# A change to a kernel

A Trainium2 kernel in Tile for eight cores. Each change is traced through the code before it is run; then its result is given, and at the end why.

## The inputs

From the reference program:

~~~python
D_MODEL = 1024
BATCH = 1
SEQ = 1024
DEPTH = 1
BRANCH_WIDTH = D_MODEL // 2
N_BRANCH = 3
HG_HEADS = 4
HG_HEAD_DIM = BRANCH_WIDTH // HG_HEADS
HG_CHUNK = 16
S5_GROUP_CH = 16
S5_GROUPS = BRANCH_WIDTH // S5_GROUP_CH
S5_STATE = 64
RG_BLOCKS = 4
RG_BLOCK_W = BRANCH_WIDTH // RG_BLOCKS
RG_CONV = 4
RG_C = 8.0
IN_COLS = 4 * BRANCH_WIDTH + BRANCH_WIDTH + 2 * BRANCH_WIDTH + N_BRANCH * D_MODEL
N_EXPERTS = 64
N_EXPERT_GROUPS = 8
TOPK_GROUPS = 4
TOP_K = 8
EXPERT_HIDDEN = D_MODEL // 4
ROUTED_SCALE = 2.5
MOE_BLOCK = 128
DN_ALPHA = (2 * DEPTH) ** 0.25
DN_BETA = (8 * DEPTH) ** -0.25
LN_EPS = 1e-5
RMS_EPS = 1e-6
kernel_name = 'hybrid_hgrn2_s5_rglru_moe_deepnorm'
~~~

The reference program's inputs, by name, type and shape, before any split over the cores:

~~~text
x: bfloat16 [1, 1024, 1024]
w_in: bfloat16 [1, 1024, 6656]
b_gate: bfloat16 [1, 3072]
hgrn_lb_logits: bfloat16 [1, 512]
hgrn_norm_w: bfloat16 [1, 512]
s5_a_re: bfloat16 [1, 32, 64]
s5_a_im: bfloat16 [1, 32, 64]
s5_b_re: bfloat16 [1, 32, 64, 16]
s5_b_im: bfloat16 [1, 32, 64, 16]
s5_c_re: bfloat16 [1, 32, 16, 64]
s5_c_im: bfloat16 [1, 32, 16, 64]
s5_d: bfloat16 [1, 512]
s5_log_dt: bfloat16 [1, 32]
s5_glu_w: bfloat16 [1, 512, 512]
s5_glu_b: bfloat16 [1, 512]
rg_conv_w: bfloat16 [1, 4, 512]
rg_conv_b: bfloat16 [1, 512]
rg_wa: bfloat16 [1, 4, 128, 128]
rg_ba: bfloat16 [1, 512]
rg_wx: bfloat16 [1, 4, 128, 128]
rg_bx: bfloat16 [1, 512]
rg_lambda: bfloat16 [1, 512]
w_branch: bfloat16 [1, 3, 512, 1024]
w_out: bfloat16 [1, 1024, 1024]
ln1_g: bfloat16 [1, 1024]
ln1_b: bfloat16 [1, 1024]
router_w: bfloat16 [1, 1024, 64]
router_bias: bfloat16 [1, 64]
exp_w1: bfloat16 [1, 64, 1024, 256]
exp_w3: bfloat16 [1, 64, 1024, 256]
exp_w2: bfloat16 [1, 64, 256, 1024]
sh_w1: bfloat16 [1, 1024, 256]
sh_w3: bfloat16 [1, 1024, 256]
sh_w2: bfloat16 [1, 256, 1024]
ln2_g: bfloat16 [1, 1024]
ln2_b: bfloat16 [1, 1024]
~~~

## The kernel

This version passes the check below. Parts that the changes do not touch are left out, as marked.

~~~python
import contextlib
import functools
import ml_dtypes
import numpy as np
from concourse import bass, mybir
from concourse.kernels.custom_comms.mesh import (
    tile_mesh_allgather_device,
    tile_mesh_alltoall_device,
    tile_mesh_reducescatter_device,
)
BF = mybir.dt.bfloat16
F32 = mybir.dt.float32
U32 = mybir.dt.uint32
U16 = mybir.dt.uint16
AF = mybir.ActivationFunctionType
ALU = mybir.AluOpType
AX = mybir.AxisListType
GROUPS = [list(range(8))]
C8 = ("core_a", "core_b", "hbm")
C4 = ("core_a", "core_b")
ALPHA = 2.0 ** 0.25
LN_EPS = 1e-5
RMS_EPS = 1e-6
CAP = 192
HC = CAP // 2
NT = 16
def input_shard_spec():
    return {
        "b_gate": (None, C8),
        "hgrn_norm_w": (None, C4),
# ... lines 31 to 49 left out
def _consts(nc):
# ... lines 51 to 55 left out
    dup = (s % 64 == t % 64).astype(np.float32)
    iota = np.broadcast_to(np.arange(CAP, dtype=np.float32), (128, CAP))
    lev = np.zeros((128, 8, 128), np.float32)
    lev[:, 0] = s == t
    for i in range(7):
        m = 1 << i
        lev[:, 1 + i] = (s // (2 * m) == t // (2 * m)) & (s % (2 * m) < m) & (t % (2 * m) >= m)
    cb = np.concatenate([ident, upper, ones, dup, iota, lev.reshape(128, -1)], axis=1)
    mult = np.concatenate([np.arange(9), 8.0 * np.arange(128)]).astype(np.float32)
    cf = np.concatenate(
# ... lines 66 to 69 left out
        ],
        axis=1,
    ).astype(np.float32)
    parity = np.repeat((np.arange(8) % 2)[:, None], 128, axis=1).astype(np.float32)
    return (
        nc.inline_tensor(cb.astype(ml_dtypes.bfloat16), name="c_mats"),
        nc.inline_tensor(cf, name="c_rows"),
# ... lines 77 to 80 left out
def kernel(tc, ins, outs):
    nc = tc.nc
    out = outs[0]
    V, S, T, G = nc.vector, nc.scalar, nc.tensor, nc.gpsimd
# ... lines 85 to 89 left out
    x1_all = nc.dram_tensor("x1_all", [1024, 1024], BF)
    partial = [nc.dram_tensor("partial%d" % i, [1152, 1024], BF) for i in range(2)]
    acc_of = [0, 1, 0, 1, 0, 1, 1, 1]
    with contextlib.ExitStack() as es:
        const = es.enter_context(tc.tile_pool(name="const", bufs=1))
        wbig = es.enter_context(tc.tile_pool(name="wbig", bufs=3))
        psum = es.enter_context(tc.tile_pool(name="psum", bufs=8, space=bass.MemoryType.PSUM))
        def ps(shape, dt=F32, name="ps"):
            return psum.tile(shape, dt, name=name, tag="ps")
        def bc(ap, shape):
            return ap.broadcast_to(shape)
        bra = contextlib.ExitStack()
        wa = bra.enter_context(tc.tile_pool(name="wa", bufs=1))
        wk = bra.enter_context(tc.tile_pool(name="wk", bufs=1))
        wk2 = bra.enter_context(tc.tile_pool(name="wk2", bufs=2))
        wks = bra.enter_context(tc.tile_pool(name="wks", bufs=6))
        wk3 = bra.enter_context(tc.tile_pool(name="wk3", bufs=3))
        win = ins["w_in"][0].rearrange("(k p) c -> p k c", p=128)
        xT = wa.tile([128, 8, 1024], BF, name="xT", offset=0)
        wq = wa.tile([128, 8, 512], BF, name="wq", offset=16384)
        wsx = wa.tile([128, 8, 192], BF, name="wsx", offset=24576)
        wxr = wa.tile([128, 8, 128], BF, name="wxr", offset=27648)
        wga = wa.tile([128, 8, 384], BF, name="wga", offset=29696)
        cm = const.tile([128, ncb], BF, name="cm")
        nc.sync.dma_start(out=cm[:], in_=cmats[:, :])
        xn = wa.tile([128, 8, 1024], BF, name="xn", offset=36864)
        def load_x(i):
            nc.sync.dma_start(out=xn[:, 2 * i : 2 * i + 2, :], in_=ins["x"][0, i * 256 : (i + 1) * 256, :].rearrange("(t p) c -> p t c", p=128))
        def load_q(j, c0):
            nc.sync.dma_start(out=wq[:, :, j * 128 : (j + 1) * 128], in_=win[:, :, bass.ds((pid_s // 2) * 128 + c0, 128)])
# ... lines 120 to 132 left out
        s5b = wk.tile([128, 2, 2, 16], BF, name="s5b")
        s5ab = wk.tile([128, 2, 3], BF, name="s5ab")
# ... lines 135 to 141 left out
        cf = const.tile([128, ncf], F32, name="cf")
        G.dma_start(out=cf[:], in_=crows[:, :])
# ... lines 144 to 146 left out
        dupm = cm[:, 384:512]
        iota = cm[:, 512 : 512 + CAP]
        levi = cm[:, 512 + CAP :].bitcast(U16).rearrange("p (l t) -> p l t", l=8)
        mult = cf[:, 0:137]
# ... lines 151 to 154 left out
        s5c = wk.tile([64, 2, 64], BF, name="s5c")
        for ri, n in enumerate(("s5_c_re", "s5_c_im")):
            G.dma_start(out=s5c[:, ri, :], in_=ins[n][0].rearrange("g c p -> (g c) p"))
        pv = wk.tile([128, 10], BF, name="pv")
# ... lines 159 to 161 left out
        S.dma_start(out=pv[:, 5:6], in_=ins["rg_conv_b"][0].unsqueeze(1))
        S.dma_start(out=pv[:, 6:10], in_=ins["rg_conv_w"][0].rearrange("k c -> c k"))
        wax = wk.tile([128, 2, 64], BF, name="wax")
        S.dma_start(out=wax[:, 0, :], in_=ins["rg_wa"][0, 0])
        S.dma_start(out=wax[:, 1, :], in_=ins["rg_wx"][0, 0])
        thsel = const.tile([128, 1], F32, name="thsel")
        nc.sync.dma_start(out=thsel[:], in_=cpar[bass.ds(pid_s, 1), :].rearrange("o p -> p o"))
        bgl = const.tile([128, 7], BF, name="bgl")
        G.dma_start(out=bgl[:, 4:7], in_=ins["b_gate"][0].rearrange("(m p) -> p m", p=128))
        G.dma_start(out=bgl[:, 0:4], in_=ins["s5_glu_b"][0].rearrange("(m p) -> p m", p=128))
        G.dma_start(out=pv[:, 4:5], in_=ins["hgrn_norm_w"][0].unsqueeze(1))
        xtok = const.tile([128, 1024], BF, name="xtok")
        G.dma_start(out=xtok[0:64, :], in_=ins["x"][0, bass.ds(pid_g * 64, 64), :])
        G.dma_start(out=xtok[64:128, :], in_=ins["x"][0, bass.ds(pid_g * 64 + 512, 64), :])
        rbias = const.tile([128, 64], BF, name="rbias")
        wr = const.tile([128, 8, 64], BF, name="wr")
        zero = const.tile([128, 1024], BF, name="zero")
        V.memset(zero[:], 0.0)
        def big(pool=None):
            return (pool or wbig).tile([128, 6144], BF, name="wbig", tag="wbig")
        def kview(ap, k):
            return ap.rearrange("p (k c) -> p k c", k=k)
        wbr = []
        for b in range(2):
            t = big()
            G.tensor_copy(out=kview(t[:], 2)[0:1, :, 0], in_=pv[0:1, 4:6])
            wbr += [t[:, i * 1024 : (i + 1) * 1024] for i in range(6)]
            for i in range(2):
                c0 = b * 6 + i * 3
                nc.sync.dma_start(out=kview(t[:, i * 3072 : (i + 1) * 3072], 3), in_=ins["w_branch"][0].rearrange("b (k p) c -> p (b k) c", p=128)[:, c0 : c0 + 3, :])
        t = big()
        G.tensor_copy(out=t[0:1, 0:2049:2048], in_=pv[0:1, 4:6])
        G.tensor_copy(out=wr[0:1, 0, 0:2], in_=pv[0:1, 4:6])
        G.tensor_copy(out=rbias[0:1, 0:2], in_=pv[0:1, 4:6])
# ... lines 196 to 201 left out
        for pt_ in partial:
            nc.sync.dma_start(out=pt_[:, :].rearrange("(r p) c -> p r c", p=128), in_=bc(zero[:].unsqueeze(1), [128, 9, 1024]))
        sched = contextlib.ExitStack()
        ET = mybir.EngineType
        sched.enter_context(tc.manual_schedule(engines={ET.Activation, ET.DVE, ET.PE, ET.Pool}))
        S.preload_act_table_set("natural_log_exp_and_others")
        for i in range(8):
# ... lines 209 to 211 left out
            if i % 2 == 0:
                V.tensor_copy(out=xT[:, :, i * 128 : (i + 1) * 128], in_=xp0[:])
            else:
                S.copy(out=xT[:, :, i * 128 : (i + 1) * 128], in_=xp0[:])
        MAGIC = 12582912.0
        TWO_PI = 6.2831845
        def rnd(dst, src):
            V.tensor_scalar(out=dst, in0=src, scalar1=MAGIC, scalar2=-MAGIC, op0=ALU.add, op1=ALU.add)
        def small(shape, name):
            return wk.tile(shape, F32, name=name)
        def stile(name):
            return wks.tile([128, 512], F32, name=name, tag="s")
        def wtile(name):
            return wk.tile([128, 512], F32, name=name)
        are, aim, dt_ = small([128, 2], "are"), small([128, 2], "aim"), small([128, 2], "dt_")
        V.tensor_copy(out=are[:], in_=s5ab[:, :, 0])
        V.tensor_copy(out=aim[:], in_=s5ab[:, :, 1])
        S.activation(out=dt_[:], in_=s5ab[:, :, 2], func=AF.Exp)
        xr_, cyc = small([128, 2], "xr_"), small([128, 2], "cyc")
        V.tensor_mul(out=xr_[:], in0=are[:], in1=dt_[:])
        V.tensor_mul(out=cyc[:], in0=aim[:], in1=dt_[:])
        V.tensor_scalar(out=cyc[:], in0=cyc[:], scalar1=1.0 / (2.0 * np.pi), scalar2=None, op0=ALU.mult)
        rt = small([128, 2], "rt")
        rnd(rt[:], cyc[:])
        V.tensor_sub(out=cyc[:], in0=cyc[:], in1=rt[:])
# ... lines 237 to 241 left out
        def proj(lhs, t0, n, name):
            p = ps([lhs.shape[2], n], F32, name)
            for k in range(8):
                T.matmul(p[:], lhsT=lhs[:, k, :], rhs=xT[:, k, t0 if not isinstance(t0, int) else slice(t0, t0 + n)], start=k == 0, stop=k == 7)
            return p
        def logsig(p, name):
            e, l, f = stile(name + "e"), stile(name + "l"), stile(name + "f")
            V.tensor_scalar(out=e[:], in0=p[:], scalar1=-1.0, scalar2=43.0, op0=ALU.mult, op1=ALU.min)
            S.activation(out=e[:], in_=e[:], func=AF.Exp)
            S.activation(out=l[:], in_=e[:], func=AF.Ln, bias=1.0)
            S.activation(out=f[:], in_=l[:], func=AF.Exp, scale=-1.0)
            return e, l, f
        def cumulated(e, l, f, name):
            b = wk.tile([128, 513], F32, name=name + "b")
            G.memset(b[:, 0:1], 0.0)
            V.tensor_tensor_scan(out=b[:, 1:513], data0=l[:], data1=l[:], initial=0.0, op0=ALU.add, op1=ALU.bypass)
            k = wk.tile([128, 512], BF, name=name + "k")
            V.tensor_mul(out=k[:], in0=e[:], in1=f[:])
            return k, b
        bxp = wa.tile([128, 2, 2, 8, 128], BF, name="bxp", offset=36864)
        cxp = wa.tile([128, 2, 2, 9, 128], BF, name="cxp", offset=45056)
# ... lines 263 to 268 left out
        V.tensor_sub(out=ph[:], in0=ph[:], in1=rr_[:])
        V.tensor_scalar(out=ph2[:], in0=ph[:], scalar1=0.25, scalar2=None, op0=ALU.add)
        rnd(rr_[:], ph2[:])
        V.tensor_sub(out=ph2[:], in0=ph2[:], in1=rr_[:])
# ... lines 273 to 276 left out
        xrp = wk.tile([128, 1027], BF, name="xrp")
        G.memset(xrp[:, 0:3], 0.0)
        for h in range(2):
            px = proj(wxr, h * 512, 512, "px")
            S.copy(out=xrp[:, 3 + h * 512 : 3 + (h + 1) * 512], in_=px[:])
        u5 = wk.tile([128, 512], BF, name="u5")
        gxg = wk.tile([128, 512], BF, name="gxg")
        gxr = wk.tile([128, 512], BF, name="gxr")
# ... lines 285 to 289 left out
        pvf = wk.tile([128, 10], F32, name="pvf")
        G.tensor_copy(out=pvf[:, 5:10], in_=pv[:, 5:10])
        dg = wk.tile([128, 4, 128], BF, name="dg")
# ... lines 293 to 295 left out
        T.matmul(pvp[:], lhsT=dupm, rhs=pv[:, 0:4], start=True, stop=True)
        S.copy(out=pvf[:, 0:4], in_=pvp[:])
        normw, convb, s5d = pvf[:, 4:5], pvf[:, 5:6], pvf[:, 3:4]
        lam = pvf[:, 2:3]
        c4 = wk.tile([128, 4], F32, name="c4")
        S.activation(out=c4[:, 0:1], in_=lam, func=AF.Abs)
        S.activation(out=c4[:, 0:1], in_=c4[:, 0:1], func=AF.Exp, scale=-1.0)
        S.activation(out=c4[:, 0:1], in_=c4[:, 0:1], func=AF.Ln, bias=1.0)
        selm = wk.tile([128, 64], BF, name="selm")
        G.tensor_sub(out=selm[:], in0=ident[:, 64:128], in1=ident[:, 0:64])
        bah = wk.tile([128, 2], F32, name="bah")
        G.tensor_scalar(out=bah[:], in0=pvf[:, 0:2], scalar1=0.5, scalar2=None, op0=ALU.mult)
        G.tensor_scalar(out=c4[:, 1:2], in0=lam, scalar1=-1.0, scalar2=0.0, op0=ALU.mult, op1=ALU.max)
        G.tensor_add(out=c4[:, 2:3], in0=c4[:, 0:1], in1=c4[:, 1:2])
        G.tensor_scalar(out=c4[:, 3:4], in0=c4[:, 2:3], scalar1=-2.0, scalar2=None, op0=ALU.mult)
        c8 = wk.tile([128, 1], F32, name="c8")
        G.tensor_scalar(out=c8[:], in0=c4[:, 2:3], scalar1=-4.0, scalar2=None, op0=ALU.mult)
        tiny = wk.tile([128, 2], F32, name="tiny")
        G.memset(tiny[:, 0:1], 0.25e-18)
        G.memset(tiny[:, 1:2], 4.0 * RMS_EPS)
        G.tensor_scalar(out=pvf[:, 4:5], in0=pv[:, 4:5], scalar1=0.5, scalar2=None, op0=ALU.mult)
        bglh = const.tile([128, 7], F32, name="bglh")
        G.tensor_scalar(out=bglh[:], in0=bgl[:], scalar1=0.5, scalar2=None, op0=ALU.mult)
        scT = wk.tile([128, 4, 128], BF, name="scT")
        G.memset(scT[:], 0.0)
        V.scalar_tensor_tensor(out=selm[:], in0=selm[:], scalar=thsel[:, 0:1], in1=ident[:, 0:64], op0=ALU.mult, op1=ALU.add)
# ... lines 322 to 334 left out
        v0 = wk.tile([128, 4, 128], BF, name="v0")
        V.tensor_copy(out=v0[:], in_=v0p[:])
        S.preload_act_table_set("silu_and_others")
        snt, cst = small([128, 2, 137], "snt"), small([128, 2, 137], "cst")
        S.activation(out=snt[:], in_=ph[:], func=AF.Sin, scale=TWO_PI)
        S.activation(out=cst[:], in_=ph2[:], func=AF.Sin, scale=TWO_PI)
        hs, tx = small([128, 2], "hs"), small([128, 2], "tx")
        S.activation(out=hs[:], in_=cyc[:], func=AF.Sin, scale=TWO_PI / 2)
        S.activation(out=tx[:], in_=xr_[:], func=AF.Tanh, scale=0.5)
        dfs = [None]
        def level_diff(L):
            m = 1 << (L - 1)
            nb = 512 // (2 * m)
            bv = bb[:, 1:513].rearrange("p (n h m) -> p n h m", h=2, m=m)
            df = wk2.tile([128, 512], F32, name="df")
            dfv = df[:].rearrange("p (n h m) -> p n h m", h=2, m=m)
            ref = bv[:, :, 0, m - 1 : m]
            G.tensor_tensor(out=dfv[:, :, 0, :], in0=bc(ref, [128, nb, m]), in1=bv[:, :, 0, :], op=ALU.subtract)
            V.tensor_tensor(out=dfv[:, :, 1, :], in0=bv[:, :, 1, :], in1=bc(ref, [128, nb, m]), op=ALU.subtract)
            dfs.append(df)
        def level_exp(L):
            ee = wk.tile([128, 512], BF, name="ee%d" % L)
            S.activation(out=ee[:], in_=dfs[L][:], func=AF.Exp, scale=-1.0)
            ees.append(ee)
        ees = [None]
        level_diff(1)
# ... lines 361 to 365 left out
        vv = wk.tile([128, 4, 128], BF, name="vv")
        V.tensor_copy(out=vv[:], in_=vp[:])
        xc = wk.tile([128, 1024], BF, name="xc")
# ... lines 369 to 375 left out
        V.tensor_scalar(out=u0[:], in0=tx[:], scalar1=-1.0, scalar2=1.0, op0=ALU.mult, op1=ALU.add)
        V.tensor_mul(out=d_[:], in0=are[:], in1=are[:])
        V.reciprocal(out=u0[:], in_=u0[:])
        V.tensor_mul(out=ni[:], in0=mag[:, :, 1], in1=snt[:, :, 1])
        V.scalar_tensor_tensor(out=em[:], in0=tx[:], scalar=2.0, in1=u0[:], op0=ALU.mult, op1=ALU.mult)
        V.tensor_mul(out=u1[:], in0=hs[:], in1=hs[:])
        V.tensor_mul(out=nr[:], in0=em[:], in1=cst[:, :, 1])
        V.tensor_mul(out=u0[:], in0=aim[:], in1=aim[:])
        V.scalar_tensor_tensor(out=nr[:], in0=u1[:], scalar=-2.0, in1=nr[:], op0=ALU.mult, op1=ALU.add)
        V.tensor_add(out=d_[:], in0=d_[:], in1=u0[:])
        qr, qi, u2 = small([128, 2], "qr"), small([128, 2], "qi"), small([128, 2], "u2")
        V.tensor_mul(out=u2[:], in0=ni[:], in1=aim[:])
        V.reciprocal(out=d_[:], in_=d_[:])
        V.tensor_mul(out=qr[:], in0=nr[:], in1=are[:])
        V.tensor_mul(out=qi[:], in0=ni[:], in1=are[:])
        V.tensor_mul(out=u1[:], in0=nr[:], in1=aim[:])
        V.tensor_add(out=qr[:], in0=qr[:], in1=u2[:])
        V.tensor_sub(out=qi[:], in0=qi[:], in1=u1[:])
        V.tensor_mul(out=qr[:], in0=qr[:], in1=d_[:])
        V.tensor_mul(out=qi[:], in0=qi[:], in1=d_[:])
        pw = small([128, 2, 2, 9], "pw")
        V.tensor_mul(out=pw[:, :, 0, :], in0=mag[:], in1=cst[:, :, 0:9])
        V.tensor_mul(out=pw[:, :, 1, :], in0=mag[:], in1=snt[:, :, 0:9])
        def cmul(dre, dim_, ar, ai, br, bi, shape, neg_im=False):
            t0, t1 = wk2.tile(shape, F32, name="cm0"), wk2.tile(shape, F32, name="cm1")
            t2, t3 = wk2.tile(shape, F32, name="cm0"), wk2.tile(shape, F32, name="cm1")
            V.tensor_tensor(out=t0[:], in0=ar, in1=br, op=ALU.mult)
            V.tensor_tensor(out=t1[:], in0=ai, in1=bi, op=ALU.mult)
            V.tensor_tensor(out=t2[:], in0=ar, in1=bi, op=ALU.mult)
            V.tensor_tensor(out=t3[:], in0=ai, in1=br, op=ALU.mult)
            V.tensor_tensor(out=dre, in0=t0[:], in1=t1[:], op=ALU.subtract)
            if neg_im:
                V.scalar_tensor_tensor(out=dim_, in0=t2[:], scalar=-1.0, in1=t3[:], op0=ALU.mult, op1=ALU.subtract)
            else:
                V.tensor_tensor(out=dim_, in0=t2[:], in1=t3[:], op=ALU.add)
        bbar = small([128, 2, 2, 16], "bbar")
# ... lines 412 to 415 left out
        for j in range(2):
            tb = wk2.tile([128, 2, 8, 16], F32, name="tb")
# ... lines 418 to 420 left out
            tcx = wk2.tile([128, 2, 9, 16], F32, name="tcx")
# ... lines 422 to 439 left out
        S.activation(out=thr[:], in_=rps[:], func=AF.Tanh, bias=bah[:, 0:1], scale=0.5)
        S.activation(out=thi[:], in_=ips[:], func=AF.Tanh, bias=bah[:, 1:2], scale=0.5)
        uu = wa.tile([128, 512], F32, name="uu", offset=24576)
        ixc = wa.tile([128, 512], F32, name="ixc", offset=26624)
        S.activation(out=uu[:], in_=thr[:], func=AF.Tanh, bias=c4[:, 3:4], scale=c4[:, 3:4])
        V.scalar_tensor_tensor(out=ixc[:], in0=thi[:], scalar=1.0, in1=xcp[:], op0=ALU.add, op1=ALU.mult)
        qq = wk.tile([128, 512], BF, name="qq")
        gg = wk.tile([128, 512], BF, name="gg")
# ... lines 448 to 454 left out
        S.activation(out=ra[:], in_=thr[:], func=AF.Exp, bias=c8[:, 0:1], scale=c8[:, 0:1])
        level_exp(1)
        level_exp(2)
        gsend = wk.tile([128, 8, 3, 2, 64], BF, name="gsend")
        def gate_proj(th):
            for j in range(3):
                gp = proj(wga[:, :, j * 128 : (j + 1) * 128], th * 512, 512, "gp")
                S.activation(out=gsend[:, :, j, th, :], in_=gp[:].rearrange("p (s i) -> p s i", s=8), func=AF.Tanh, scale=0.5, bias=bglh[:, 4 + j : 5 + j])
        gate_proj(0)
        bt = wa.tile([128, 4, 8, 128], BF, name="bt", offset=54272)
        def bt_part(q, copy):
            pt = ps([128, 8, 128], BF, "btp")
            for k in range(8):
                T.transpose(pt[:, k, :], bxp[:, q // 2, q % 2, k, :], ident)
            copy(out=bt[:, q], in_=pt[:])
        for L in range(3, 8):
            level_diff(L)
            level_exp(L)
            if L > 3:
                bt_part(L - 4, S.copy if L == 5 else V.tensor_copy)
        b3 = bb[:, 1:513].rearrange("p (n t) -> p n t", n=4)
        dq = wk.tile([128, 4, 128], F32, name="dq")
        G.tensor_tensor(out=dq[:], in0=b3, in1=bc(bb[:, 0:512].rearrange("p (n t) -> p n t", n=4)[:, :, 0:1], [128, 4, 128]), op=ALU.subtract)
        S.activation(out=dq[:], in_=dq[:], func=AF.Exp, scale=-1.0)
        d0 = stile("d0")
        nl = wk.tile([128, 1], F32, name="nl")
        V.tensor_scalar(out=nl[:], in0=b0[:, 512:513], scalar1=-1.0, scalar2=None, op0=ALU.mult)
        S.activation(out=d0[:], in_=b0[:, 1:513], func=AF.Exp, bias=nl[:, 0:1])
# ... lines 483 to 486 left out
        k0d = wk.tile([128, 512], BF, name="k0d")
        G.tensor_mul(out=k0d[:], in0=k0[:], in1=d0[:])
        kd = wk.tile([128, 3, 128], BF, name="kd")
        G.tensor_tensor(out=kd[:], in0=dkv, in1=kk[:].rearrange("p (n t) -> p n t", n=4)[:, 0:3, :], op=ALU.mult)
        qi_ = wk.tile([128, 4, 128], BF, name="qi_")
# ... lines 492 to 495 left out
        kt = wk.tile([128, 8, 128], BF, name="kt")
# ... lines 497 to 501 left out
        def level_mul(L):
            if L == 0:
                qls[L], kls[L] = qq, kk
            elif L < 8:
                qls[L] = wk3.tile([128, 512], BF, name="ql")
                kls[L] = wk3.tile([128, 512], BF, name="kl")
                eng = G if L in (4, 5) else V
                eng.tensor_mul(out=qls[L][:], in0=ees[L][:], in1=qq[:])
                eng.tensor_mul(out=kls[L][:], in0=ees[L][:], in1=kk[:])
        def level_mm(L):
            sp = ps([128, 4, 128], F32, "sp")
            for c in range(4):
                T.matmul(sp[:, c, :], lhsT=kls[L][:, c * 128 : (c + 1) * 128], rhs=qls[L][:, c * 128 : (c + 1) * 128], start=True, stop=True)
            sps[L] = sp
# ... lines 516 to 531 left out
        k0t = wk.tile([128, 4, 128], BF, name="k0t")
        S.copy(out=k0t[:], in_=k0tp[:])
        ktp = ps([128, 3, 128], BF, "ktp")
        for c in range(3):
            T.transpose(ktp[:, c, :], kd[:, c, :], ident)
        ktt = wk.tile([128, 3, 128], BF, name="ktt")
        S.copy(out=ktt[:], in_=ktp[:])
        S.preload_act_table_set("gelu_apprx_tanh_and_others")
        S.activation(out=gxg[:], in_=gxr[:], func=AF.Gelu_apprx_tanh)
# ... lines 541 to 543 left out
        for h in range(2):
            sl = slice(h * 64, h * 64 + 64)
            buv = bup[h][:].rearrange("p (j r) n -> p j r n", j=2)
            tt = [wk2.tile([128, 2, 64], F32, name="cm%d" % (i % 2)) for i in range(4)]
# ... lines 548 to 557 left out
        h4 = wk.tile([128, 2, 2, 129], BF, name="h4")
        G.memset(h4[:, :, :, 0:1], 0.0)
        for ri, op, eng in ((0, ALU.subtract, V), (1, ALU.add, G)):
            hm = wk2.tile([128, 512], F32, name="df")
# ... lines 562 to 571 left out
        sst = wk.tile([128, 4, 128], F32, name="sst")
# ... lines 573 to 578 left out
        sbf = wk.tile([128, 4, 128], BF, name="sbf")
        S.copy(out=sbf[:], in_=sst[:])
        yps = [ps([128, 512], F32, "yp") for h in range(2)]
        yvs = [yps[h][:].rearrange("c (n j) -> c n j", j=8) for h in range(2)]
# ... lines 583 to 586 left out
        def y_part(h, js):
            sl = slice(h * 64, h * 64 + 64)
            for j in js:
                for q in range(4):
                    T.matmul(yvs[h][:, :, j], lhsT=cxp[:, q // 2, q % 2, j + 1, :], rhs=h4[:, q // 2, q % 2, sl], start=False, stop=(j == 7 and q == 3), skip_group_check=True)
        ybs = wk.tile([128, 8, 2, 64], BF, name="ybs")
        for L in range(8):
# ... lines 594 to 615 left out
        hls = wk.tile([64, 1], F32, name="hls")
        V.tensor_copy(out=hls[:], in_=hl[:])
        V.tensor_tensor_scan(out=hh[0:64, :], data0=ra[0:64, :], data1=sq[0:64, :], initial=hls[:, 0:1], op0=ALU.mult, op1=ALU.add)
        yc = wk.tile([128, 512], BF, name="yc")
        V.tensor_mul(out=yc[:], in0=hh[:], in1=gxg[:])
        osq = wk.tile([128, 512], BF, name="osq")
# ... lines 622 to 628 left out
        ycs = wk.tile([128, 8, 2, 64], BF, name="ycs")
        for h in range(2):
            sl = slice((1 - h) * 64, (1 - h) * 64 + 64)
            ycp = ps([128, 512], F32, "ycp")
            T.matmul(ycp[:], lhsT=dupm[sl, :], rhs=yc[sl, :], start=True, stop=True)
            S.copy(out=ycs[:, :, h, :], in_=ycp[:].rearrange("p (s i) -> p s i", s=8))
        V.tensor_mul(out=rs[:], in0=rs[:], in1=op_[:])
        ya = wk.tile([128, 512], BF, name="ya")
        V.scalar_tensor_tensor(out=ya[:], in0=rs[:], scalar=normw, in1=gg[:], op0=ALU.mult, op1=ALU.mult)
        gt = const.tile([128, 8, 384], BF, name="gt")
        rawc = const.tile([128, 8, 128], BF, name="rawc")
        rawb = const.tile([128, 8, 128], BF, name="rawb")
        yTa = const.tile([128, 8, 64], BF, name="yTa")
# ... lines 642 to 652 left out
        yTaf = yTa[:].rearrange("p (h t) i -> p h (t i)", t=2)
        sched.close()
        bra.close()
        lnp = es.enter_context(tc.tile_pool(name="lnp", bufs=1, reuse_waits="tile"))
        lnrow = lnp.tile([128, 4, 1024], BF, name="lnrow")
        for i, n in enumerate(("ln1_g", "ln1_b", "ln2_g", "ln2_b")):
            nc.sync.dma_start(out=lnrow[:, i, :], in_=ins[n][0].partition_broadcast(128))
        wbig2 = es.enter_context(tc.tile_pool(name="wbig2", bufs=6, reuse_waits="tile"))
        t = big(wbig2)
        wout += [t[:, i * 1024 : (i + 1) * 1024] for i in range(4)]
        nc.sync.dma_start(out=kview(t[:, 0:4096], 4), in_=ins["w_out"][0, 512:1024].rearrange("(k p) c -> p k c", p=128))
        sh2 = kview(t[:, 4096:6144], 2)
        nc.sync.dma_start(out=sh2, in_=ins["sh_w2"][0].rearrange("(k p) c -> p k c", p=128))
        srcs = (("exp_w1", 8), ("exp_w3", 8), ("exp_w2", 2))
        def load_piece(t, e, i, after=None, eng=None):
            if after is not None:
                eng(out=t[0:1, i * 2048 : i * 2048 + 1], in_=after)
            n, k = srcs[i]
            nc.sync.dma_start(out=kview(t[:, i * 2048 : (i + 1) * 2048], k), in_=ins[n][0, e].rearrange("(k p) c -> p k c", p=128))
        def expert_views(t):
            return [kview(t[:, i * 2048 : (i + 1) * 2048], k) for i, (_, k) in enumerate(srcs)]
        def load_expert(e, pool=None, after=None, eng=G.tensor_copy):
            t = big(pool)
            for i in range(3):
                load_piece(t, e, i, after, eng)
            return expert_views(t)
        wexp = [load_expert(0, wbig2)]
        t = big(wbig2)
        G.tensor_copy(out=t[0:1, 0:2049:2048], in_=yTa[0:1, 0, 0:2])
        sh1, sh3 = kview(t[:, 0:2048], 8), kview(t[:, 2048:4096], 8)
        nc.sync.dma_start(out=sh1, in_=ins["sh_w1"][0].rearrange("(k p) c -> p k c", p=128))
        nc.sync.dma_start(out=sh3, in_=ins["sh_w3"][0].rearrange("(k p) c -> p k c", p=128))
        wexp += [load_expert(e, wbig2, yTa[0:1, 0, 0:1]) for e in range(1, 4)]
        tk = es.enter_context(tc.tile_pool(name="tk", bufs=1, reuse_waits="tile"))
        tk3 = es.enter_context(tc.tile_pool(name="tk3", bufs=4, reuse_waits="tile"))
        tk2 = es.enter_context(tc.tile_pool(name="tk2", bufs=2, reuse_waits="tile"))
        yT = tk.tile([128, 12, 128], BF, name="yT")
# ... lines 690 to 692 left out
                sl = slice(q * 64, q * 64 + 64)
                V.tensor_copy(out=yT[sl, 4 * b : 4 * b + 4, :], in_=rvw[sl, :, q, :])
        glup = ps([128, 4, 128], F32, "glup")
        for m in range(4):
            for k in range(4):
                T.matmul(glup[:, m, :], lhsT=wglu[:, k, m * 128 : (m + 1) * 128], rhs=yT[:, 4 + k, :], start=k == 0, stop=k == 3)
        gl = tk.tile([128, 4, 128], BF, name="gl")
        for m in range(4):
            S.activation(out=gl[:, m, :], in_=glup[:, m, :], func=AF.Tanh, scale=0.5, bias=bglh[:, m : m + 1])
        y2 = tk.tile([128, 4, 128], BF, name="y2")
        V.tensor_scalar(out=gl[:], in0=gl[:], scalar1=0.5, scalar2=0.5, op0=ALU.mult, op1=ALU.add)
        V.tensor_mul(out=y2[:], in0=gl[:], in1=yT[:, 4:8, :])
        mT = tk.tile([128, 8, 128], BF, name="mT")
        for n in range(2):
            msl_t = tk.tile([128, 4, 128], F32, name="mix")
            msl = msl_t[:]
            for bi, b in enumerate((2, 1, 0)):
                bp = ps([128, 4, 128], F32, "bp")
                for e in range(4):
                    for k in range(4):
                        r = yTaf[:, k, :] if b == 0 else (y2[:, k, :] if b == 1 else yT[:, 8 + k, :])
                        T.matmul(bp[:, e, :], lhsT=wbr[4 * b + k][:, (n * 4 + e) * 128 : (n * 4 + e + 1) * 128], rhs=r, start=k == 0, stop=k == 3)
                gsl = gtv[:, b * 8 + n * 4 : b * 8 + n * 4 + 4, :]
                if bi == 0:
                    V.scalar_tensor_tensor(out=msl, in0=gsl, scalar=1.0, in1=bp[:], op0=ALU.add, op1=ALU.mult)
                else:
                    tm = tk2.tile([128, 4, 128], F32, name="tm")
                    V.scalar_tensor_tensor(out=tm[:], in0=gsl, scalar=1.0, in1=bp[:], op0=ALU.add, op1=ALU.mult)
                    V.tensor_add(out=(msl if bi == 1 else mT[:, n * 4 : n * 4 + 4, :]), in0=tm[:], in1=msl)
        t4 = big()
        wexp.append(expert_views(t4))
        z = tk.tile([128, 1024], F32, name="z")
        for n in range(2):
            op2 = ps([128, 512], F32, "op2")
            for k in range(8):
                T.matmul(op2[:], lhsT=mT[:, k, :], rhs=wout[k][:, n * 512 : (n + 1) * 512], start=k == 0, stop=k == 7)
            sl = slice(n * 512, (n + 1) * 512)
            V.scalar_tensor_tensor(out=z[:, sl], in0=xtok[:, sl], scalar=2.0 * ALPHA, in1=op2[:], op0=ALU.mult, op1=ALU.add)
        def layernorm(dst, src, gi, eps, name, np_=2, st=None):
            w = 1024 // np_
            if st is None:
                st = tk.tile([128, np_, 6], F32, name=name + "st")
                for n in range(np_):
                    V.bn_stats(out=st[:, n, :], in_=src[:, n * w : (n + 1) * w])
            mv = tk.tile([128, 2], F32, name=name + "mv")
            V.bn_aggr(out=mv[:], in_=st[:])
            rstd = tk.tile([128, 1], F32, name=name + "r")
            V.tensor_scalar(out=rstd[:], in0=mv[:, 1:2], scalar1=eps, scalar2=None, op0=ALU.add)
            S.activation(out=rstd[:], in_=rstd[:], func=AF.Ln)
            S.activation(out=rstd[:], in_=rstd[:], func=AF.Exp, scale=-0.5)
            for n in range(np_):
                sl = slice(n * w, (n + 1) * w)
                V.scalar_tensor_tensor(out=src[:, sl], in0=src[:, sl], scalar=mv[:, 0:1], in1=lnrow[:, gi, sl], op0=ALU.subtract, op1=ALU.mult)
                V.scalar_tensor_tensor(out=dst[:, sl], in0=src[:, sl], scalar=rstd[:, 0:1], in1=lnrow[:, gi + 1, sl], op0=ALU.mult, op1=ALU.add)
        x1 = tk.tile([128, 1024], F32, name="x1")
        layernorm(x1[:], z[:], 0, 4.0 * LN_EPS, "l1")
        x1b = tk.tile([128, 1024], BF, name="x1b")
        V.tensor_copy(out=x1b[:], in_=x1[:])
        wl = tk.tile([128, 8, 16], BF, name="wl")
        disp = es.enter_context(contextlib.ExitStack())
        cc = disp.enter_context(tc.collective(replica_groups=GROUPS, shared_outs=[x1_all[:, :], wl[:]], sems=2))
        inc_x = cc.remote_dma_broadcast_einops(x1_all[:, :], x1b[:], remote_sem=cc.sems[0], repeat="R p c -> S (R p) c")
        x1tp = ps([128, 8, 128], BF, "x1tp")
        for k in range(8):
            T.transpose(x1tp[:, k, :], x1b[:, k * 128 : (k + 1) * 128], ident)
        x1T = tk.tile([128, 8, 128], BF, name="x1T")
        V.tensor_copy(out=x1T[:], in_=x1tp[:])
        lg = ps([128, 64], F32, "lg")
        for k in range(8):
            T.matmul(lg[:], lhsT=x1T[:, k, :], rhs=wr[:, k, :], start=k == 0, stop=k == 7)
        sc = tk.tile([128, 64], F32, name="sc")
        V.tensor_scalar(out=sc[:], in0=lg[:], scalar1=-1.0, scalar2=80.0, op0=ALU.mult, op1=ALU.min)
        S.activation(out=sc[:], in_=sc[:], func=AF.Exp)
        V.tensor_scalar(out=sc[:], in0=sc[:], scalar1=1.0, scalar2=None, op0=ALU.add)
        V.reciprocal(out=sc[:], in_=sc[:])
        bi_ = tk.tile([128, 8, 8], F32, name="bi_")
        V.tensor_add(out=bi_[:].rearrange("p a b -> p (a b)"), in0=sc[:], in1=rbias[:])
        top = tk.tile([128, 8, 8], F32, name="top")
        for g in range(8):
            V.max(out=top[:, g, :], in_=bi_[:, g, :])
        gs = tk.tile([128, 8], F32, name="gs")
        V.tensor_add(out=gs[:], in0=top[:, :, 0], in1=top[:, :, 1])
        gtop = tk.tile([128, 8], F32, name="gtop")
        V.max(out=gtop[:], in_=gs[:])
        gm = tk.tile([128, 8], F32, name="gm")
        V.tensor_scalar(out=gm[:], in0=gs[:], scalar1=gtop[:, 3:4], scalar2=-1.0, op0=ALU.is_ge, op1=ALU.add)
        V.tensor_scalar(out=gm[:], in0=gm[:], scalar1=1e30, scalar2=None, op0=ALU.mult)
        mk = tk.tile([128, 8, 8], F32, name="mk")
        V.tensor_tensor(out=mk[:], in0=bi_[:], in1=bc(gm[:].unsqueeze(2), [128, 8, 8]), op=ALU.add)
        mkf = mk[:].rearrange("p a b -> p (a b)")
        t8 = tk.tile([128, 8], F32, name="t8")
        V.max(out=t8[:], in_=mkf)
        rp = tk.tile([128, 64], F32, name="rp")
        V.match_replace(out=rp[:], in_to_replace=t8[:], in_values=mkf, imm_value=-3e38)
        sel = tk.tile([128, 64], F32, name="sel")
        V.tensor_tensor(out=sel[:], in0=rp[:], in1=mkf, op=ALU.not_equal)
        wt = tk.tile([128, 64], F32, name="wt")
        wsum = tk.tile([128, 1], F32, name="wsum")
        V.tensor_mul(out=wt[:], in0=sel[:], in1=sc[:])
        V.reduce_sum(out=wsum[:], in_=wt[:], axis=AX.X)
        V.reciprocal(out=wsum[:], in_=wsum[:])
        wtb = tk.tile([128, 2, 64], BF, name="wtb")
        V.tensor_scalar(out=wtb[:, 0, :], in0=wt[:], scalar1=wsum[:, 0:1], scalar2=2.5, op0=ALU.mult, op1=ALU.mult)
        V.tensor_copy(out=wtb[:, 1, :], in_=sel[:])
        wsnd = tk.tile([128, 8, 16], BF, name="wsnd")
        V.tensor_copy(out=wsnd[:, :, 0:8], in_=wtb[:, 0, :].rearrange("p (s e) -> p s e", s=8))
        V.tensor_copy(out=wsnd[:, :, 8:16], in_=wtb[:, 1, :].rearrange("p (s e) -> p s e", s=8))
        inc_w = cc.remote_dma_broadcast_einops(wl[:], wsnd[:], remote_sem=cc.sems[1], rearrange="R P S F -> S P R F")
        cc.wait_inc(cc.sems[1], inc_w, acquire=[wl[:]])
        cc.wait_inc(cc.sems[0], inc_x, acquire=[x1_all[:, :]])
        disp.close()
        def ffn_hidden(w1, w3, xin, n, name):
            h1, h3 = ps([128, 2, n], F32, name + "1"), ps([128, 2, n], F32, name + "3")
            for (hp, w) in ((h1, w1), (h3, w3)):
                for m in range(2):
                    for k in range(8):
                        T.matmul(hp[:, m, :], lhsT=w[:, k, m * 128 : (m + 1) * 128], rhs=xin[:, k, :], start=k == 0, stop=k == 7)
            sg = tk2.tile([128, 2, n], BF, name=name + "s")
            S.activation(out=sg[:], in_=h1[:], func=AF.Silu)
            hT = tk3.tile([128, 2, n], BF, name=name + "h")
            V.tensor_mul(out=hT[:], in0=sg[:], in1=h3[:])
            return hT
        hS = ffn_hidden(sh1, sh3, x1T, 128, "sh")
        z2 = z
        for n in range(2):
            sp2 = ps([128, 512], F32, "sp2")
            for k in range(2):
                T.matmul(sp2[:], lhsT=hS[:, k, :], rhs=sh2[:, k, n * 512 : (n + 1) * 512], start=k == 0, stop=k == 1)
            V.scalar_tensor_tensor(out=z2[:, n * 512 : (n + 1) * 512], in0=x1[:, n * 512 : (n + 1) * 512], scalar=ALPHA, in1=sp2[:], op0=ALU.mult, op1=ALU.add)
        sched.enter_context(tc.manual_schedule(engines={mybir.EngineType.Activation, mybir.EngineType.PE, mybir.EngineType.DVE, mybir.EngineType.Pool}))
        msk = tk.tile([128, 8, 8], BF, name="msk")
        V.tensor_copy(out=msk[:], in_=wl[:, :, 8:16])
        posp = ps([128, 64], F32, "posp")
        mskf = msk[:].rearrange("p r e -> p (r e)")
        T.matmul(posp[:], lhsT=upper, rhs=mskf, start=True, stop=False, skip_group_check=True)
        for s_ in range(1, 8):
            T.matmul(posp[:, s_ * 8 :], lhsT=onesm, rhs=mskf[:, 0 : 64 - s_ * 8], start=False, stop=s_ == 7, skip_group_check=True)
        pos = tk.tile([128, 8, 8], F32, name="pos")
        V.tensor_scalar(out=pos[:].rearrange("p r e -> p (r e)"), in0=mskf, scalar1=-4096.0, scalar2=4096.0, op0=ALU.mult, op1=ALU.add)
        V.tensor_add(out=pos[:].rearrange("p r e -> p (r e)"), in0=pos[:].rearrange("p r e -> p (r e)"), in1=posp[:])
        for i in range(3):
            load_piece(t4, 4, i, msk[0:1, 0, 0:1], V.tensor_copy)
        wexp.append(load_expert(5, None, msk[0:1, 0, 0:1], V.tensor_copy))
        vals = tk.tile([128, 8, 8, 4], BF, name="vals")
        for r in range(8):
            G.memset(vals[:, r, :, 0], 128.0 * r)
        G.tensor_copy(out=vals[:, :, :, 1].rearrange("p r e -> p (r e)"), in_=bc(pidx, [128, 64]))
        G.memset(vals[:, :, :, 3], 1.0)
        V.tensor_copy(out=vals[:, :, :, 2], in_=wl[:, :, 0:8])
        iv = tk.tile([HC, NT, 8], F32, name="iv")
        ix = tk.tile([HC, NT, 2], U32, name="ix")
        padc = tk.tile([128, 1], F32, name="padc")
        V.tensor_scalar(out=padc[:], in0=pidx, scalar1=1024.0, scalar2=None, op0=ALU.add)
        tk4 = es.enter_context(tc.tile_pool(name="tk4", bufs=4, reuse_waits="tile"))
        xgrs, xgTs, ohs, ips_, hTs = {}, {}, {}, {}, {}
        gtf = gt[:].rearrange("p r c -> p (r c)")
        xbuf = [gtf[:, i * 1024 : (i + 1) * 1024] for i in range(3)]
        xbuf += [rawb[:].rearrange("p r c -> p (r c)"), rawc[:].rearrange("p r c -> p (r c)"), xtok[:], zero[:], mT[:].rearrange("p a b -> p (a b)")]
        xbuf += [tk4.tile([128, 1024], BF, name="xgr")[:] for _ in range(4)]
        todo = []
        def onehots(e):
            oh = tk2.tile([128, 8, CAP], BF, name="oh")
            for r in range(8):
                (G if e < 2 and r > 5 else V).tensor_scalar(out=oh[:, r, :], in0=iota, scalar1=pos[:, r, e : e + 1], scalar2=None, op0=ALU.is_equal)
            ohs[e] = oh
        def slots(e):
            ip = ps([HC, 2, 4], F32, "ip")
            for h in range(2):
                for r in range(8):
                    T.matmul(ip[:, h, :], lhsT=ohs[e][:, r, h * HC : (h + 1) * HC], rhs=vals[:, r, e, :], start=r == 0, stop=r == 7)
            ips_[e] = ip
        def gather(e):
            es_ = slice(2 * e, 2 * e + 2)
            V.tensor_copy(out=iv[:, es_, 0:4], in_=ips_[e][:])
            V.tensor_add(out=ix[:, es_, 0], in0=iv[:, es_, 0], in1=iv[:, es_, 1])
            V.tensor_add(out=iv[:, es_, 4], in0=iv[:, es_, 0], in1=iv[:, es_, 1])
            V.tensor_scalar(out=iv[:, es_, 5], in0=iv[:, es_, 3], scalar1=-1.0, scalar2=1.0, op0=ALU.mult, op1=ALU.add)
            V.scalar_tensor_tensor(out=ix[:, es_, 1], in0=iv[:, es_, 5], scalar=padc[0:HC, 0:1], in1=iv[:, es_, 4], op0=ALU.mult, op1=ALU.add)
            for g in (2 * e, 2 * e + 1):
                xgr = xbuf[g % len(xbuf)][0:HC, :]
                G.indirect_dma_start(out=xgr, out_offset=None, in_=x1_all[:, :], in_offset=bass.IndirectOffsetOnAxis(ap=ix[:, g, 0:1], axis=0))
                xgrs[g] = xgr
        def transposed(e):
            xgT = tk2.tile([128, 8, CAP], BF, name="xgT")
            for h in range(2):
                xp = ps([128, 8, HC], BF, "xp")
                for k in range(8):
                    T.transpose(xp[:, k, :], xgrs[2 * e + h][:, k * 128 : (k + 1) * 128], ident[0:HC, 0:HC])
                (V.tensor_copy if h == 0 else S.copy)(out=xgT[:, :, h * HC : (h + 1) * HC], in_=xp[:])
            xgTs[e] = xgT
        def hidden(e):
            hTs[e] = ffn_hidden(wexp[e][0], wexp[e][1], xgTs[e], CAP, "ex")
        def output(e):
            for h in range(2):
                g = 2 * e + h
                yo = tk3.tile([HC, 1024], BF, name="yo")
                for n in range(2):
                    yp2 = ps([HC, 512], F32, "yp2")
                    for k in range(2):
                        T.matmul(yp2[:], lhsT=hTs[e][:, k, h * HC : (h + 1) * HC], rhs=wexp[e][2][:, k, n * 512 : (n + 1) * 512], start=k == 0, stop=k == 1)
                    if n == 0:
                        S.activation(out=yo[:, 0:512], in_=yp2[:], func=AF.Copy, scale=iv[:, g, 2:3])
                    else:
                        V.tensor_scalar(out=yo[:, 512:1024], in0=yp2[:], scalar1=iv[:, g, 2:3], scalar2=None, op0=ALU.mult)
                G.indirect_dma_start(out=partial[acc_of[e]][:, :], out_offset=bass.IndirectOffsetOnAxis(ap=ix[:, g, 1:2], axis=0), in_=yo[:], in_offset=None, compute_op=ALU.add)
                if todo:
                    todo.pop(0)()
        onehots(0)
        slots(0)
        onehots(1)
        gather(0)
        slots(1)
        onehots(2)
        gather(1)
        slots(2)
        onehots(3)
        gather(2)
        transposed(0)
        slots(3)
        gather(3)
        late = {6: big(), 7: big(wbig2)}
        wexp += [expert_views(late[6]), expert_views(late[7])]
        paced = [(late[e], e, i) for e in (6, 7) for i in range(3)]
        def step(e):
            if e < 4:
                onehots(e + 4)
            hidden(e)
            if e < 4:
                slots(e + 4)
                gather(e + 4)
            if e < 7:
                transposed(e + 1)
            for j in ((0, 1), (2, 3), (4, 5))[e] if e < 3 else ():
                load_piece(*paced[j], hTs[e][0:1, 0, 0:1], S.copy)
            output(e)
        for e in range(3):
            step(e)
        cnt = ps([128, 8, 8], F32, "cnt")
        T.matmul(cnt[:].rearrange("p r e -> p (r e)"), lhsT=onesm, rhs=mskf, start=True, stop=True)
        cex = tk.tile([128, 16], F32, name="cex")
        V.tensor_reduce(out=cex[:, 0:8], in_=cnt[:].rearrange("p r e -> p e r"), axis=AX.X, op=ALU.add)
        V.reduce_max(out=cex[:, 8:9], in_=cex[:, 0:8], axis=AX.X)
        V.tensor_scalar(out=cex[:, 9:14], in0=mult[:, 9 + HC // 4 : 9 + 5 * HC // 4 + 1 : HC // 4], scalar1=cex[:, 8:9], scalar2=None, op0=ALU.is_lt)
        V.reduce_sum(out=cex[:, 14:15], in_=cex[:, 9:14], axis=AX.X)
        nxt = tk.tile([128, 1], mybir.dt.int32, name="nxt")
        V.tensor_copy(out=nxt[:], in_=cex[:, 14:15])
        step(3)
        step(4)
        pieces = []
        for _ in range(4):
            t = big(wbig2)
            pieces += [kview(t[:, i * 2048 : (i + 1) * 2048], 8) for i in range(3)]
        fr, fin = [pieces[0:4], pieces[4:8]], pieces[8:12]
        yfin = mT[:].rearrange("p a b -> p (a b)")
        l2st = tk.tile([128, 4, 6], F32, name="l2st")
        incs = [{}, {}]
        def collect(a, i):
            incs[a][i] = cc.remote_dma_broadcast_einops(fr[a][i], partial[a][0:1024, i * 256 : (i + 1) * 256], remote_sem=cc.sems[4 * a + i], rearrange="R (S p) c -> S p R c")
        with tc.collective(replica_groups=GROUPS, shared_outs=pieces, sems=12) as cc:
            todo += [functools.partial(collect, 0, i) for i in range(4)]
            for e in range(5, 8):
                step(e)
            n_extra = nc.values_load(nxt[0:1, 0:1], min_val=0, max_val=5)
            with tc.If(n_extra > 0):
                with tc.For_i(0, n_extra, 1):
                    posf = pos[:].rearrange("p r e -> p (r e)")
                    V.tensor_scalar(out=posf, in0=posf, scalar1=-float(CAP), scalar2=None, op0=ALU.add)
                    for e in range(8):
                        t = big()
                        for i in range(3):
                            load_piece(t, e, i)
                        wexp[e] = expert_views(t)
                        acc_of[e] = 1
                        onehots(e)
                        slots(e)
                        gather(e)
                        transposed(e)
                        hidden(e)
                        output(e)
            S.preload_act_table_set("natural_log_exp_and_others")
            for i in range(4):
                collect(1, i)
            for a in range(2):
                for i in range(4):
                    cc.wait_inc(cc.sems[4 * a + i], incs[a][i], acquire=[fr[a][i]])
                    fs = ps([128, 256], F32, "fs")
                    for r in range(8):
                        T.matmul(fs[:], lhsT=ident, rhs=fr[a][i][:, r, :], start=r == 0, stop=r == 7)
                    zc = z2[:, i * 256 : (i + 1) * 256]
                    V.tensor_add(out=zc, in0=zc, in1=fs[:])
                    if a == 1:
                        V.bn_stats(out=l2st[:, i, :], in_=zc)
            layernorm(yfin, z2[:], 2, LN_EPS, "l2", 4, l2st)
            incs = [cc.remote_dma_broadcast_einops(fin[i], yfin[:, i * 256 : (i + 1) * 256], remote_sem=cc.sems[8 + i], repeat="R p c -> S p R c") for i in range(4)]
            for i in range(4):
                cc.wait_inc(cc.sems[8 + i], incs[i], acquire=[fin[i]])
                for h in range(2):
                    nc.sync.dma_start(out=out[0, h * 512 : (h + 1) * 512, i * 256 : (i + 1) * 256].rearrange("(r i) c -> i r c", r=8), in_=fin[i][h * 64 : (h + 1) * 64])
        sched.close()
~~~

## The check

Each version is built for the chip and then run in the instruction-level simulator with its race detector on. The run must end, and the outputs must be finite and agree with the reference within bounds. A version can fail by a data race, a semaphore race, a deadlock, NaN or inf, wrong values, a read of memory that it has not written, or a refusal by the build. The simulator fills memory that was never written with NaN and refuses most reads of bytes that still belong to an earlier tile. Tile gives a tile its slot at its first write; tiles of one tag take their slots in the order in which the code first writes them, while other ready work may be reordered; a deadlock over slots is found when the kernel is built. The race detector takes semaphore waits and drains, with what follows from them, as order. Queue order serves between TensorE's matmuls and transposes, except in the row-tile case below; on another engine it does not order a compute instruction's write after an earlier compute instruction's read, whatever the distance. It also counts as data races, when nothing orders them, two engines on one PSUM bank and 32-partition quadrant, reads included; two matmuls from different row tiles of one tiling mode into one bank and quadrant; and two Pool instructions in which different Q7 cores both read or both write the same 16 partitions, the cores being counted from each operand's start partition. A wait on an engine's compute instruction covers its earlier compute instructions. Most reads of SBUF or PSUM bytes last written under another tensor's name are refused, padding included.

## Change 1, to the kernel above

~~~diff
--- before.py
+++ after.py
@@ -744,10 +744,12 @@
                 sl = slice(n * w, (n + 1) * w)
                 V.scalar_tensor_tensor(out=src[:, sl], in0=src[:, sl], scalar=mv[:, 0:1], in1=lnrow[:, gi, sl], op0=ALU.subtract, op1=ALU.mult)
                 V.scalar_tensor_tensor(out=dst[:, sl], in0=src[:, sl], scalar=rstd[:, 0:1], in1=lnrow[:, gi + 1, sl], op0=ALU.mult, op1=ALU.add)
+            return rstd
+        tsched = contextlib.ExitStack()
+        tsched.enter_context(tc.manual_schedule(engines={mybir.EngineType.DVE}))
         x1 = tk.tile([128, 1024], F32, name="x1")
-        layernorm(x1[:], z[:], 0, 4.0 * LN_EPS, "l1")
         x1b = tk.tile([128, 1024], BF, name="x1b")
-        V.tensor_copy(out=x1b[:], in_=x1[:])
+        l1r = layernorm(x1b[:], z[:], 0, 4.0 * LN_EPS, "l1")
         wl = tk.tile([128, 8, 16], BF, name="wl")
         disp = es.enter_context(contextlib.ExitStack())
         cc = disp.enter_context(tc.collective(replica_groups=GROUPS, shared_outs=[x1_all[:, :], wl[:]], sems=2))
@@ -775,8 +777,7 @@
         gtop = tk.tile([128, 8], F32, name="gtop")
         V.max(out=gtop[:], in_=gs[:])
         gm = tk.tile([128, 8], F32, name="gm")
-        V.tensor_scalar(out=gm[:], in0=gs[:], scalar1=gtop[:, 3:4], scalar2=-1.0, op0=ALU.is_ge, op1=ALU.add)
-        V.tensor_scalar(out=gm[:], in0=gm[:], scalar1=1e30, scalar2=None, op0=ALU.mult)
+        V.tensor_scalar(out=gm[:], in0=gs[:], scalar1=gtop[:, 3:4], scalar2=-1e30, op0=ALU.is_lt, op1=ALU.mult)
         mk = tk.tile([128, 8, 8], F32, name="mk")
         V.tensor_tensor(out=mk[:], in0=bi_[:], in1=bc(gm[:].unsqueeze(2), [128, 8, 8]), op=ALU.add)
         mkf = mk[:].rearrange("p a b -> p (a b)")
@@ -784,19 +785,15 @@
         V.max(out=t8[:], in_=mkf)
         rp = tk.tile([128, 64], F32, name="rp")
         V.match_replace(out=rp[:], in_to_replace=t8[:], in_values=mkf, imm_value=-3e38)
-        sel = tk.tile([128, 64], F32, name="sel")
-        V.tensor_tensor(out=sel[:], in0=rp[:], in1=mkf, op=ALU.not_equal)
-        wt = tk.tile([128, 64], F32, name="wt")
+        wsnd = tk.tile([128, 8, 16], BF, name="wsnd")
+        sel = wsnd[:, :, 8:16]
+        V.tensor_tensor(out=sel, in0=rp[:].rearrange("p (s e) -> p s e", s=8), in1=mk[:], op=ALU.not_equal)
+        wt = tk.tile([128, 8, 8], F32, name="wt")
         wsum = tk.tile([128, 1], F32, name="wsum")
-        V.tensor_mul(out=wt[:], in0=sel[:], in1=sc[:])
-        V.reduce_sum(out=wsum[:], in_=wt[:], axis=AX.X)
+        V.tensor_mul(out=wt[:], in0=sel, in1=sc[:].rearrange("p (s e) -> p s e", s=8))
+        V.reduce_sum(out=wsum[:], in_=wt[:].rearrange("p s e -> p (s e)"), axis=AX.X)
         V.reciprocal(out=wsum[:], in_=wsum[:])
-        wtb = tk.tile([128, 2, 64], BF, name="wtb")
-        V.tensor_scalar(out=wtb[:, 0, :], in0=wt[:], scalar1=wsum[:, 0:1], scalar2=2.5, op0=ALU.mult, op1=ALU.mult)
-        V.tensor_copy(out=wtb[:, 1, :], in_=sel[:])
-        wsnd = tk.tile([128, 8, 16], BF, name="wsnd")
-        V.tensor_copy(out=wsnd[:, :, 0:8], in_=wtb[:, 0, :].rearrange("p (s e) -> p s e", s=8))
-        V.tensor_copy(out=wsnd[:, :, 8:16], in_=wtb[:, 1, :].rearrange("p (s e) -> p s e", s=8))
+        V.tensor_scalar(out=wsnd[:, :, 0:8], in0=wt[:], scalar1=wsum[:, 0:1], scalar2=2.5, op0=ALU.mult, op1=ALU.mult)
         inc_w = cc.remote_dma_broadcast_einops(wl[:], wsnd[:], remote_sem=cc.sems[1], rearrange="R P S F -> S P R F")
         cc.wait_inc(cc.sems[1], inc_w, acquire=[wl[:]])
         cc.wait_inc(cc.sems[0], inc_x, acquire=[x1_all[:, :]])
@@ -812,13 +809,16 @@
             hT = tk3.tile([128, 2, n], BF, name=name + "h")
             V.tensor_mul(out=hT[:], in0=sg[:], in1=h3[:])
             return hT
+        G.scalar_tensor_tensor(out=x1[:], in0=z[:], scalar=l1r[:, 0:1], in1=lnrow[:, 1, :], op0=ALU.mult, op1=ALU.add)
         hS = ffn_hidden(sh1, sh3, x1T, 128, "sh")
         z2 = z
+        sp2s = []
         for n in range(2):
             sp2 = ps([128, 512], F32, "sp2")
             for k in range(2):
                 T.matmul(sp2[:], lhsT=hS[:, k, :], rhs=sh2[:, k, n * 512 : (n + 1) * 512], start=k == 0, stop=k == 1)
-            V.scalar_tensor_tensor(out=z2[:, n * 512 : (n + 1) * 512], in0=x1[:, n * 512 : (n + 1) * 512], scalar=ALPHA, in1=sp2[:], op0=ALU.mult, op1=ALU.add)
+            sp2s.append(sp2)
+        tsched.close()
         sched.enter_context(tc.manual_schedule(engines={mybir.EngineType.Activation, mybir.EngineType.PE, mybir.EngineType.DVE, mybir.EngineType.Pool}))
         msk = tk.tile([128, 8, 8], BF, name="msk")
         V.tensor_copy(out=msk[:], in_=wl[:, :, 8:16])
@@ -830,9 +830,6 @@
         pos = tk.tile([128, 8, 8], F32, name="pos")
         V.tensor_scalar(out=pos[:].rearrange("p r e -> p (r e)"), in0=mskf, scalar1=-4096.0, scalar2=4096.0, op0=ALU.mult, op1=ALU.add)
         V.tensor_add(out=pos[:].rearrange("p r e -> p (r e)"), in0=pos[:].rearrange("p r e -> p (r e)"), in1=posp[:])
-        for i in range(3):
-            load_piece(t4, 4, i, msk[0:1, 0, 0:1], V.tensor_copy)
-        wexp.append(load_expert(5, None, msk[0:1, 0, 0:1], V.tensor_copy))
         vals = tk.tile([128, 8, 8, 4], BF, name="vals")
         for r in range(8):
             G.memset(vals[:, r, :, 0], 128.0 * r)
@@ -853,7 +850,7 @@
         def onehots(e):
             oh = tk2.tile([128, 8, CAP], BF, name="oh")
             for r in range(8):
-                (G if e < 2 and r > 5 else V).tensor_scalar(out=oh[:, r, :], in0=iota, scalar1=pos[:, r, e : e + 1], scalar2=None, op0=ALU.is_equal)
+                (G if e == 0 and r > 6 else V).tensor_scalar(out=oh[:, r, :], in0=iota, scalar1=pos[:, r, e : e + 1], scalar2=None, op0=ALU.is_equal)
             ohs[e] = oh
         def slots(e):
             ip = ps([HC, 2, 4], F32, "ip")
@@ -899,20 +896,21 @@
                     todo.pop(0)()
         onehots(0)
         slots(0)
+        gather(0)
         onehots(1)
-        gather(0)
         slots(1)
+        gather(1)
         onehots(2)
-        gather(1)
         slots(2)
+        gather(2)
         onehots(3)
-        gather(2)
+        for n in range(2):
+            V.scalar_tensor_tensor(out=z2[:, n * 512 : (n + 1) * 512], in0=x1[:, n * 512 : (n + 1) * 512], scalar=ALPHA, in1=sp2s[n][:], op0=ALU.mult, op1=ALU.add)
         transposed(0)
         slots(3)
         gather(3)
-        late = {6: big(), 7: big(wbig2)}
-        wexp += [expert_views(late[6]), expert_views(late[7])]
-        paced = [(late[e], e, i) for e in (6, 7) for i in range(3)]
+        late = {4: t4, 5: big(), 6: big(), 7: big(wbig2)}
+        wexp += [expert_views(late[e]) for e in (5, 6, 7)]
         def step(e):
             if e < 4:
                 onehots(e + 4)
@@ -922,8 +920,9 @@
                 gather(e + 4)
             if e < 7:
                 transposed(e + 1)
-            for j in ((0, 1), (2, 3), (4, 5))[e] if e < 3 else ():
-                load_piece(*paced[j], hTs[e][0:1, 0, 0:1], S.copy)
+            if e < 4:
+                for i in range(3):
+                    load_piece(late[e + 4], e + 4, i, hTs[e][0:1, 0, 0:1], S.copy)
             output(e)
         for e in range(3):
             step(e)
~~~

### Trace

1. Hunks in order.
- Hunk 1: `layernorm` returns `rstd`. `tsched` puts DVE under manual schedule. The first layernorm writes `x1b` (BF) directly; `x1` is written later.
- Hunk 2: `gm` becomes one tensor_scalar with `is_lt`, `mult`.
- Hunk 3: `sel` is now a view of `wsnd[:, :, 8:16]`, `wt` is [128,8,8], and `wtb` and three copies are gone.
- Hunk 4: `G.scalar_tensor_tensor` writes `x1`. The two `sp2` PSUM tiles are kept in `sp2s`, and `tsched.close()` follows.
- Hunk 5: early loads of experts 4 and 5 are removed.
- Hunk 6: only one row of onehots(0) goes to Pool.
- Hunk 7: each gather follows its own slots, the z2 update comes after onehots(3), and `late` covers experts 4 to 7.
- Hunk 8: steps 0 to 3 each load all three pieces of expert e+4.

2. Layernorm. With np_=2, w=512, for each half: `src = (src - mean) * g`, then `dst = src * rstd + b`. With dst `x1b[:]` this is an fp32 computation rounded to BF on write, the same value the removed copy gave. Does anything read `x1` before its new write? Its readers are the two z2 updates in hunk 7, and the transposes use `x1b`. The G line stands above both in program order, so the read depends on that write. The second layernorm discards its return, and its tiles are named "l2...", so `l1r` keeps its own "l1r" tile. This closes.

3. The G instruction: `out=x1[:], in0=z[:], scalar=l1r[:, 0:1], in1=lnrow[:, 1, :]`, op0 mult, op1 add. At that point z holds `(z-mean)*g` and lnrow index 1 is ln1_b (gi+1 with gi=0), so the formula matches what was removed. Are the operands legal on Pool? All four are in SBUF, start at partition 0 and have 128 partitions; no PSUM is touched, which is the rule the Trainium skill's GPSIMD page sets. The scalar is fp32 [128,1]. The printed kernel uses tensor_scalar, tensor_tensor and tensor_mul on G, but this form only on V. The Trainium skill does not say whether this opcode exists on Pool. That point stays open as a residual risk.

4. Does the later z write race with that Pool read? The z2 update writes z, reads `x1`, and is on DVE. It needs `x1` complete, so the Pool instruction that read z has finished. Tile records both the write-after-read on z and the read-after-write on x1. The line `in0=x1[:, n * 512 ...]` closes it.

5. `gm`. For gs at or above the fourth largest, is_lt gives 0 and 0 * -1e30 = -0; added to `bi_` it changes nothing. Otherwise it gives -1e30. The old form gave (1-1)*1e30 = 0 or -1e30. Values equal; `is_lt` with a pointer scalar already appears in `cex`. Two scalars, one pointer and one immediate, as before.

6. `sel`. `rp` viewed as (s e) with s=8 is [128,8,8], as is `mk[:]`; output is 0 or 1, exact in BF. `wt = sel * sc` reads sel from the BF half in fp32 arithmetic. The reduce over the flattened 64 gives wsum as before. The final tensor_scalar writes `wsnd[:, :, 0:8]` with one BF rounding, as wtb did. All 16 columns per source are written: 8:16 by not_equal, 0:8 by the scale. No reduction output is BF, so no low-precision accumulation arises. `inc_w` sends `wsnd[:]` after both.

7. Can manual DVE order stall? The sequence is layernorm, x1T copy, sc, routing, wsnd, then the shared expert's hT. Each needs only earlier DVE results or PE, ACT and DMA work, and none of those needs later DVE work. `rstd` passes through ACT between DVE instructions, and ACT needs only the earlier tensor_scalar. The collective opens after `tsched` and `disp.close()` comes before `tsched.close()`. `msk` waits for `wl`, which peers send from `wsnd`, already issued earlier on every core. No cycle.

8. PSUM slots: tag "ps", 8 banks. Allocation runs sh1, sh3, sp2, sp2, posp, ip0, ip1, ip2, then xp, xp, ip3. Before the z2 updates the live tiles are two sp2, posp until `pos` is added, and the ips until their gathers. With sh1 and sh3 still unreleased that is 8 at the very most: 2+2+1+3. The 9th, xp of transposed(0), comes after the z2 updates on DVE, which themselves need sp2 matmuls and `x1` only, neither behind an xp on PE. So the xp write can wait without a cycle. PE and DVE share no bank unordered, because each tile has its own bank and Tile tracks it.

9. First trips of the new order. onehots(0) writes oh slot 0; slots(0) reads it; gather(0) on DVE waits for ip0. onehots(1) uses slot 1. onehots(2) reuses slot 0 after slots(0), issued earlier on PE. onehots(3) reuses slot 1 after slots(1). In step(0), onehots(4) takes slot 0, whose reader slots(2) precedes. In step(3), onehots(7) takes slot 1 after slots(5) from step(1). No wait points forward.

10. Gather destinations: g=0..2 in gt, 3 rawb, 4 rawc, 5 xtok, 6 zero, 7 mT. gt's gate reads, xtok's z reads and mT's op2 matmuls all precede x1b, which precedes every gather by data. `zero` is read by the DMAs that clear `partial`, tracked by Tile. The indirect DMA writes rows 0 to 95 and transposes read `[0:HC]`, so nothing unwritten is read.

11. Expert weights. wexp indices: 0; 1 to 3; 4 from t4; then 5, 6, 7. Removing the append of 5 is matched by `for e in (5, 6, 7)`. Pool wbig has three slots. Earlier occupants are wbr and a third tile whose code is partly left out; visible readers (branch, glu, op2 matmuls) precede. First writes are now t4 in step 0, 5 in step 1, 6 in step 2, the order of creation. In the extra loop further tiles wait for readers from steps 4 to 6, earlier on PE.

12. wbig2 has six slots: wout/sh2, exp0, sh1/sh3, exp1, exp2, exp3. late[7] is seventh, first written in step(3), by when the wout/sh2 slot, whose last reader is the sp2 matmul, is free. `pieces` are four more, in slots read at the latest in step(2). Created after step(4), so late[7] is written first. No slot cycle.

13. Load order within step(e): `hidden(e)` makes hTs[e]; `S.copy` of one element marks each piece; the DMA overwrites it after that copy. Expert e+4 is used in step(e+4). The marks at columns 0, 2048 and 4096 are the first element of each DMA view, so each DMA overwrites its mark. Copies on partition 0 are legal on ACT.

14. onehots(0) splits seven rows to V and one to G on distinct columns, all SBUF. The tk pool shrinks by wtb and the separate sel, so space closes.

15. Weighing. No ordering, slot or value fault emerges. The riskiest new access is the Pool write of `x1` from z; `in0=x1[:, ...]` in the z2 update orders it, with the remaining doubt being the opcode on Pool. A pass is expected.

Verdict before the run: it passes the check (chance of passing: 83 in 100).

### Result

The version was refused by the build.

~~~text
ValueError: I-1517: Engine Pool is invalid for TensorScalarPtr instruction. Must be DVE. A scalar_tensor_tensor runs only on the Vector engine (DVE), and the compiler refuses the program. Use nc.vector.scalar_tensor_tensor
~~~

## Trying a fix

Step 3 left this opcode open: hunk 4's `G.scalar_tensor_tensor` into `x1` is the TensorScalarPtr that I-1517 refuses on Pool. To keep `(z * rstd) + ln1_b` off DVE, `onehots` already runs a pointer-scalar `tensor_scalar` on G, and `selm`'s neighbours use `G.tensor_add`, so two instructions serve.

~~~diff
--- before.py
+++ after.py
@@ -810,5 +810,6 @@
             V.tensor_mul(out=hT[:], in0=sg[:], in1=h3[:])
             return hT
-        G.scalar_tensor_tensor(out=x1[:], in0=z[:], scalar=l1r[:, 0:1], in1=lnrow[:, 1, :], op0=ALU.mult, op1=ALU.add)
+        G.tensor_scalar(out=x1[:], in0=z[:], scalar1=l1r[:, 0:1], scalar2=None, op0=ALU.mult)
+        G.tensor_add(out=x1[:], in0=x1[:], in1=lnrow[:, 1, :])
         hS = ffn_hidden(sh1, sh3, x1T, 128, "sh")
         z2 = z
~~~

Both instruction forms already build on Pool in the printed kernel. The second reads `x1` after the first writes it, which Tile orders, and both start at partition 0. The z2 update still waits for the finished `x1`, so the write to z follows its read. No tile or space is added. The remaining risk is a fault elsewhere in the change that the build refusal hid, such as in the new schedule or weight loads. Chance of passing: 86 in 100.

The patched version passed the check.

The run confirms that the `G.tensor_scalar` and `G.tensor_add` pair builds and that the whole change then passes the check; the patched version was not run on a chip. The patch cures the fault for the check and adds no order beyond what the in-place `x1` needs. It keeps the work on Pool and gives up only the single fused instruction. No other printed `scalar_tensor_tensor` is on `G`, so no other place needs mending.

## Why change 1 failed

The deciding rule comes from the message: a scalar_tensor_tensor is legal on the Vector engine only. It is a rule about engine and instruction form, so no address, slot or order of events enters. A pointer scalar alone is accepted on Pool, as the one in `onehots` shows. Before the change, `layernorm` computed `x1` with `V.scalar_tensor_tensor`, and every other printed call of that form is on `V` as well.

On a chip. The build refuses this version, so no program exists and nothing reaches a chip.

The trace in hindsight. Step 3 had the clue: it wrote that the printed kernel "uses tensor_scalar, tensor_tensor and tensor_mul on G, but this form only on V". It then left the opcode as "a residual risk", and step 15 forecast a pass all the same. Operand memory, partitions and dtype were checked, but the legality of the opcode on Pool was left unsettled.

The printed code pointed the other way before the run. Where `G` does two operations in one instruction it uses a single-tensor-input `tensor_scalar`, as in `G.tensor_scalar(out=c4[:, 1:2], in0=lam, scalar1=-1.0, scalar2=0.0, ...)`. That evidence is suggestive and does not prove the rule.

The failure rests on none of the ordering, slot and value steps, 4 to 14. The patched version keeps the schedule that they traced, with one more Pool instruction, and it passed.

To carry over. When a change moves an instruction to another engine, or adds one there, check that this engine accepts that instruction form as well as its operands. A `scalar_tensor_tensor` belongs on the Vector engine, and on Pool the same sum can be split into a `tensor_scalar` and a `tensor_add`.
